# A change to a kernel

A Trainium2 kernel in raw Bass. Each change is traced through the code before it is run; then its result is given, and at the end why.

## The inputs

From the reference program:

~~~python
D_MODEL = 1024
BATCH = 1
SEQ = 512
DEPTH = 1
DEC_BATCH = 8
DEC_SEQ = 1
PAST_LEN = 4096
PAGE_SIZE = 128
MIX_WIDTH = D_MODEL
POOL_WIDTH = MIX_WIDTH // 2
POOL_WINDOWS = (2, 4, 8, 16)
POOL_GROUPS = len(POOL_WINDOWS)
POOL_GROUP_DIM = POOL_WIDTH // POOL_GROUPS
POOL_BUF = max(POOL_WINDOWS) - 1
SSD_WIDTH = MIX_WIDTH - POOL_WIDTH
SSD_HEAD_DIM = 64
SSD_HEADS = SSD_WIDTH // SSD_HEAD_DIM
SSD_GROUPS = 2
SSD_STATE = 64
SSD_CONV = 4
SSD_CHUNK = 128
SSD_BC = SSD_GROUPS * SSD_STATE
CONV_DIM = SSD_WIDTH + 2 * SSD_BC
IN_DIM = POOL_WIDTH + SSD_WIDTH + CONV_DIM + SSD_HEADS
N_EXPERT_GROUPS = 4
EXPERTS_PER_GROUP = 8
EXPERT_TOP_K = 2
EXPERT_FF = 256
PLE_DIM = 256
EPS = 1e-6
kernel_name = 'hybrid_pool_ssd_hmoe_step'
~~~

The reference program's inputs, by name, type and shape:

~~~text
x_prompt: float32 [1, 512, 1024]
x_sample: float32 [8, 1, 1024]
p_prompt: float32 [1, 1, 512, 256]
p_sample: float32 [1, 8, 1, 256]
state_pool: float32 [1, 8, 15, 512]
state_conv: float32 [1, 8, 3, 768]
state_ssm: float32 [1, 8, 8, 64, 64]
norm_mix: float32 [1, 1024]
w_in: float32 [1, 1024, 1800]
pool_lin_w: float32 [1, 4, 128, 128]
pool_lin_b: float32 [1, 4, 128]
pool_scale: float32 [1, 512]
conv_w: float32 [1, 4, 768]
conv_b: float32 [1, 768]
dt_bias: float32 [1, 8]
a_log: float32 [1, 8]
d_skip: float32 [1, 8]
ssd_norm: float32 [1, 512]
w_out: float32 [1, 1024, 1024]
norm_ffn: float32 [1, 1024]
router_grp_w: float32 [1, 1024, 4]
router_grp_b: float32 [1, 4]
router_exp_w: float32 [1, 1024, 32]
router_exp_b: float32 [1, 32]
exp_w_gate: float32 [1, 4, 8, 1024, 256]
exp_w_up: float32 [1, 4, 8, 1024, 256]
exp_w_down: float32 [1, 4, 8, 256, 1024]
norm_ple: float32 [1, 1024]
ple_gate_w: float32 [1, 1024, 1024]
ple_gate_b: float32 [1, 1024]
ple_proj_w: float32 [1, 256, 1024]
norm_final: float32 [1024]
~~~

## The kernel

This version passes the check below. Parts that the changes do not touch are left out, as marked.

~~~python
import concourse.bass as bass
from concourse import mybir
from contextlib import ExitStack
F32 = mybir.dt.float32
BF16 = mybir.dt.bfloat16
I32 = mybir.dt.int32
U32 = mybir.dt.uint32
ALU = mybir.AluOpType
ACT = mybir.ActivationFunctionType
AX = mybir.AxisListType
P = 128
D = 1024
KT = D // P
SEQ, NS = 512, 8
TOK = SEQ + NS
HALF = TOK // 2
NT = 5
ROWS = [128, 128, 128, 128, NS]
TAIL = [4, 0, 1, 2, 3]
ORDER = [0, 1, 4, 2, 3]
# ... lines 21 to 24 left out
PW, NG, WINS, BUF = 512, 4, (2, 4, 8, 16), 15
# ... lines 26 to 34 left out
NB = NE + EXTRA
U = 4
NBT = NB + 2 * U
NP_ = NBT // 2
MAIN = NE // 2
NBX = NBT - NE
HEAD = 24
HP = HEAD // 2
NGU, NDN = 7, 5
EPS = 1e-6
def gu_slot(b):
    return (b + 4) % NGU if b < HEAD else (b - HEAD) % U
def dn_slot(b):
    return b % NDN if b < HEAD else (b - HEAD) % U
LOOP_GU = [sum(gu_slot(b) == s for b in range(HEAD)) for s in range(U)]
LOOP_DN = [sum(dn_slot(b) == s for b in range(HEAD)) for s in range(U)]
GU = KT * 2 * FF
DN = 2 * D
V_MIX, V_PB, V_PS, V_CW, V_CB, V_SN, V_FFN, V_PLE, V_GFN, NV = 0, 8, 12, 16, 40, 46, 50, 58, 66, 74
C_ID, C_CAUSAL, C_BEFORE, C_ONES, C_I2, C_INV, C_POOLSEL, C_IOTA, C_TOKID, C_EPS = (
    0, 128, 256, 384, 512, 576, 640, 672, 736, 746)
NCONST = 752
H_EXP, H_ROW, NHEAD = 0, 512, 1536
def shape_constants(np):
    c = np.zeros((P, NCONST), np.float32)
    i = np.arange(P)
    c[:, C_ID:C_ID + P] = np.eye(P)
    c[:, C_CAUSAL:C_CAUSAL + P] = i[None, :] >= i[:, None]
    c[:, C_BEFORE:C_BEFORE + P] = i[:, None] < i[None, :]
    c[:, C_ONES:C_ONES + P] = 1
    c[:, C_I2:C_I2 + 64] = (i[:, None] % 64) == np.arange(64)[None, :]
    for g, w in enumerate(WINS):
        c[:, C_INV + 16 * g:C_INV + 16 * g + 16] = 1.0 / np.minimum(np.arange(16) + 1, w)
        for b in range(NS):
            for tau in range(BUF):
                c[b * BUF + tau, C_POOLSEL + 8 * g + b] = tau >= BUF + 1 - w
    c[:, C_IOTA:C_IOTA + S] = np.arange(S)
    for t in range(NT):
        for k in range(2):
            c[:, C_TOKID + 2 * t + k] = 2 * (t * P + i) + k - EMPTY
    c[:, C_EPS] = EPS
    h = np.zeros((NH, NHEAD), np.float32)
    for t in range(4):
        for p in range(P):
            h[2 * t + p // 64, H_EXP + t * P + p] = 1
    for k in range(NH):
        h[k, H_ROW + k * P:H_ROW + (k + 1) * P] = 1
    return c, h
def build(nc, a, o):
    ctx = ExitStack()
    with ctx:
        def sem(name):
            return ctx.enter_context(nc.semaphore(name))
        class Steps:
            def __init__(self, eng, own):
                self.eng, self.own, self.n = eng, own, 0
            def __call__(self, ins):
                self.n += 1
                ins.then_inc(self.own, 1)
                self.eng.wait_ge(self.own, self.n)
        top = [0]
# ... lines 96 to 129 left out
        const = at(R_const, NCONST)
        ident = const[:, C_ID:C_ID + P]
        ones = const[:, C_ONES:C_ONES + P]
        eps = const[:, C_EPS:C_EPS + 1]
        h1 = at(R_x, NT, D)
# ... lines 135 to 152 left out
        junk = at(R_g, D)
# ... lines 154 to 185 left out
        posh = at(R_pos, 2 * NT, S)
        blkx = at(R_pos + 2 * NT * S, 2 * NT, NBX)
        G = at(R_g, 2, D)
        sg = mem[S:2 * S, R_act:R_act + 2 * FF].rearrange("p (a b) -> p a b", b=FF)
        act_tok = mem[S:2 * S, R_dt:R_dt + 2 * FF].rearrange("p (a b) -> p a b", b=FF)
        actT = at(R_actT, 2, 2 * S)
        ysb = at(R_row, 2, D)
        Yg = at(R_gu, 2 * NT, D)
        yout = at(R_gu + 2 * NT * D, NT, D)
        sm = [R_small]
        def small(*shape, rows=P):
            r = at(sm[0], *shape, rows=rows)
            n = 1
            for s in shape:
                n *= s
            sm[0] += n
            assert sm[0] <= R_small + 1184
# ... lines 203 to 209 stand in the diff
        te = small(NC_, NH)
        cd = small(NC_, NH)
        xcs = small(XT, NS, TAPS)
        cprod = stmp[:, 0, 0:XT * NS * TAPS].rearrange("p (m b k) -> p m b k", b=NS, k=TAPS)
        vs = v[:, :, BUF + SEQ:BUF + TOK]
        vsum = small(NG, NS)
        cst = small(XT, 11)
        vst = small(NG, 23)
        dx = small(4, NS + 1)
        ys = small(4, NS)
        h9 = small(NS + 1, rows=NH)
        hv = small(4, rows=NH)
        rbias = small(NL)
        w_rt = small(KT, NL)
        idle = small(8)
        g_ffn = vec[:, V_GFN:V_GFN + KT]
        ss0 = small(NT)
        wgt = small(NT, 2)
        t_sq = small(NT, 2)
        t_part = small(NT)
        f_sq = small(NT, 3)
        f_part = small(NT, 2)
# ... lines 232 to 312 left out
        s_rstd_u = sem("s_rstd_u")
# ... lines 314 to 329 left out
        s_cst_T = sem("s_cst_T")
        s_cst_out = sem("s_cst_out")
        s_cst_ready = sem("s_cst_ready")
        s_diag_ready = sem("s_diag_ready")
        s_dt_exp = sem("s_dt_exp")
        s_dt_ln = sem("s_dt_ln")
        s_dt_neg = sem("s_dt_neg")
        s_dt_ready = sem("s_dt_ready")
        s_dt_u = sem("s_dt_u")
        s_dta_ready = sem("s_dta_ready")
        s_eE_done = sem("s_eE_done")
        s_eE_out = sem("s_eE_out")
        s_exp_a = sem("s_exp_a")
        s_f_T = sem("s_f_T")
        s_f_g = sem("s_f_g")
        s_f_gb = sem("s_f_gb")
        s_f_h2 = sem("s_f_h2")
# ... lines 347 to 355 stand in the diff
        s_gated = sem("s_gated")
        s_gn_done = sem("s_gn_done")
        s_gn_ln = sem("s_gn_ln")
        s_gn_out = sem("s_gn_out")
        s_h9_ready = sem("s_h9_ready")
        s_idle = sem("s_idle")
        s_inproj_done = sem("s_inproj_done")
        s_inproj_out = sem("s_inproj_out")
        s_lg_done = sem("s_lg_done")
        s_lg_out = sem("s_lg_out")
        s_m_ready = sem("s_m_ready")
        s_mixP_ready = sem("s_mixP_ready")
        s_mix_ready = sem("s_mix_ready")
        s_oh_ready = sem("s_oh_ready")
        s_outp_done = sem("s_outp_done")
        s_outp_out = sem("s_outp_out")
        s_pads = sem("s_pads")
# ... lines 373 to 379 stand in the diff
        s_rt_ready = sem("s_rt_ready")
        s_samp_done = sem("s_samp_done")
        s_scan1_done = sem("s_scan1_done")
        s_scan1_out = sem("s_scan1_out")
        s_seg_exp = sem("s_seg_exp")
        s_sg_ready = sem("s_sg_ready")
        s_sq_out = sem("s_sq_out")
        s_states_T = sem("s_states_T")
        s_states_in = sem("s_states_in")
        s_te_in = sem("s_te_in")
        s_te_ready = sem("s_te_ready")
        s_uT_ready = sem("s_uT_ready")
        s_uTr_done = sem("s_uTr_done")
        s_uTr_out = sem("s_uTr_out")
        s_u_ready = sem("s_u_ready")
        s_up_done = sem("s_up_done")
        s_vst_ready = sem("s_vst_ready")
# ... lines 397 to 417 left out
        def _(sp):
# ... lines 419 to 422 left out
            sp.dma_start(const, a["consts"]).then_inc(ld_const, 16)
            for t in range(NT):
                src = a["x_prompt"][0, t * P:(t + 1) * P, :] if t < 4 else a["x_sample"][:, 0, :]
                sp.dma_start(h1[0:ROWS[t], t, :], src).then_inc(ld_x[t], 16)
# ... lines 427 to 503 left out
            for t in TAIL:
                sp.dma_start(Yg[0:ROWS[t], 2 * t:2 * t + 2, :],
                             y_dram[2 * t * P:2 * (t * P + ROWS[t]), :].rearrange("(p k) n -> p k n", k=2)
                             ).then_inc(yg_full[t], 16)
            for i, t in enumerate(TAIL):
                rows = ROWS[t]
# ... lines 510 to 512 left out
                dst = o["y_p"][0, t * P:(t + 1) * P, :] if t < 4 else o["y_s"][:, 0, :]
                sp.dma_start(dst, yout[0:rows, t, :]).then_inc(st_out, 16)
            t = TAIL[NT - 1]
            for h in (1, 0):
                if h == 0:
                    sp.wait_ge(s_f_ya, 1)
                hh = slice(h * 512, (h + 1) * 512)
                sp.dma_start(o["y_p"][0, t * P:(t + 1) * P, hh], yout[:, t, hh]).then_inc(st_out, 16)
# ... lines 521 to 525 left out
        def _(pe):
            def transpose(dst, src, n):
                return pe.transpose(dst, src, ident[0:n, 0:n])
# ... lines 529 to 560 left out
            for t in range(NT):
                R = ROWS[t]
# ... lines 563 to 576 left out
            for g in range(NG):
                ins = pe.matmul(PS[7][:, 256 + g * NS:256 + (g + 1) * NS], spool[:, g * P:(g + 1) * P],
                                const[0:NS * BUF, C_POOLSEL + 8 * g:C_POOLSEL + 8 * g + 8], start=True, stop=True)
# ... lines 580 to 658 left out
            def mix_col(k, t):
                R = ROWS[t]
                return v[:, k, BUF + t * P:BUF + t * P + R] if k < NG else mixT[:, k, t * P:t * P + R]
            def out_product(i, h, k):
                return pe.matmul(PS[OUT_BANKS[i][h]][:, :], mix_col(k, ORDER[i]), w_out[:, k, h * 512:(h + 1) * 512],
# ... lines 664 to 715 left out
            def h_rows(i, half):
                t = ORDER[i]
                R = ROWS[t]
# ... lines 719 to 721 left out
                for q in range(4):
                    k = 4 * half + q
                    ins = transpose(PS[4 + half][:, q * P:q * P + R], h1[0:R, t, k * P:(k + 1) * P], R)
                ins.then_inc(s_uTr_done, 1)
            def route(i):
                R = ROWS[ORDER[i]]
# ... lines 728 to 751 left out
            def fill_slots(i):
                pe.wait_ge(s_pos_ready, i + 1)
                for k in range(2):
                    j = 2 * ORDER[i] + k
                    choice = oh[:, ORDER[i], k * NE:(k + 1) * NE].rearrange("p (b q) -> p q b", q=2)
# ... lines 757 to 769 left out
            def pleproj(j):
                t, h = TAIL[j // 2], j % 2
                R = ROWS[t]
# ... lines 773 to 886 left out
            def h2_rows(i):
                t = TAIL[i]
                R = ROWS[t]
                for half in range(2):
# ... lines 891 to 893 left out
                    for q in range(4):
                        k = 4 * half + q
                        ins = transpose(PS[6 + half][:, q * P:q * P + R], h1[0:R, t, k * P:(k + 1) * P], R)
# ... lines 897 to 914 left out
                    for q in range(parts):
                        for k in range(KT):
                            ins = pe.matmul(PS[4 if q else 2 * (i % 2) + h][:, 0:w], uTr[:, i % 2, k * P:(k + 1) * P],
                                            w_ple[:, k, h * 512 + q * w:h * 512 + (q + 1) * w], start=(k == 0), stop=(k == KT - 1))
                        ins.then_inc(s_f_g, 1)
                    if h == 0 and i + 1 < NT:
                        h2_rows(i + 1)
            for j in range(2 * NT - 2):
                pleproj(j)
            h2_rows(0)
            gate_samples()
            for j in range(2 * NT - 2, 2 * NT):
                pleproj(j)
            for i in range(1, NT):
                gates(i)
        @block.scalar
        def _(act):
# ... lines 932 to 945 stand in the diff
            act.dma_start(h9[:, NS:NS + 1], a["d_skip"].rearrange("a h -> h a")).then_inc(ld_hv, 16)
            act.dma_start(w_lin, a["pool_lin_w"][0].rearrange("g c d -> c g d")).then_inc(ld_lin, 16)
            act.dma_start(w_rt, a["rt"]).then_inc(ld_rt, 16)
            act.dma_start(rbias, a["rb"].to_broadcast((P, NL))).then_inc(ld_rt, 16)
            def out(j):
                kind, m, _, n = COLS[j]
                a0, b0 = PS[2 * (j % 2)], PS[2 * (j % 2) + 1]
                cut = SEQ - HALF
                act.wait_ge(s_inproj_done, j + 1)
                if kind == "xbc":
                    A(xbc[:, m, 3:3 + HALF], a0[:, 0:HALF], ACT.Copy)
                    A(xbc[:, m, 3 + HALF:3 + SEQ], b0[:, 0:cut], ACT.Copy)
                    A(xcs[:, m, :, 3], b0[:, cut:HALF], ACT.Copy).then_inc(s_inproj_out, 1)
                elif kind == "dt":
                    for q in range(4):
                        ins = A(dtw[0][:, q * (TOK // 4):(q + 1) * (TOK // 4)], a0[32 * q:32 * q + n, 0:TOK // 4],
                                ACT.Identity, bias=hv[:, 0:1])
# ... lines 963 to 1006 left out
                act.wait_ge(s_eE_done, t + 1)
                A(eE[:, t, :], PS[4 + t][:, :], ACT.Exp).then_inc(s_eE_out, 1)
            out(J_Z + 3)
            for t in range(4):
                act.wait_ge(s_gated, t + 1)
                A(zs[:, t, 0:SEQ], y[:, t, :], ACT.Square)
                A(zs[:, t, SEQ:TOK], ys[:, t, :], ACT.Square).then_inc(s_sq_out, 1)
            for g in range(2):
                act.wait_ge(s_gn_done, g + 1)
                for h in range(2):
                    A(rsg[:, g, h * HALF:(h + 1) * HALF], PS[2 * g + h][:, 0:HALF], ACT.Ln,
                      bias=eps, scale=1.0 / (2 * P)).then_inc(s_gn_ln, 1)
            act.wait_ge(s_gn_ln, 4)
            for g in range(2):
                A(rsg[:, g, :], rsg[:, g, :], ACT.Exp, scale=-0.5).then_inc(s_gn_out, 1)
            act.wait_ge(st_fin, 16)
            def half_square(i, h):
# ... lines 1024 to 1036 stand in the diff
                act.wait_ge(s_rstd_u, i + 1)
                if i >= 2:
                    act.wait_ge(u_stored[i % 2], 16 * (i // 2))
                A(row[0:R, i % 2, :], h1[0:R, t, :], ACT.Copy, scale=rstd[0:R, 5 + t:6 + t]).then_inc(s_u_ready, 1)
                act.wait_ge(s_u_ready, i + 1)
                act.dma_start(u_dram[t * P:t * P + R, :], row[0:R, i % 2, :]).then_inc(u_stored[i % 2], 16)
            for i in range(NT):
                half_square(i, 0)
                if i == NT - 1:
                    store_row(i - 1)
                half_square(i, 1)
                if i != NT - 2:
                    store_row(i)
            act.wait_ge(s_rt_a, 1)
            step(A(ex4, ex4, ACT.Exp))
            A(e21, e21, ACT.Exp).then_inc(s_rt_b, 1)
            def silu_gate(s):
                A(sg[:, s % 2, :], PS[0][0:S, 0:FF], ACT.Silu).then_inc(s_sg_ready, 1)
# ... lines 1055 to 1068 left out
            with act.Fori(0, n) as i:
                for s in range(U):
                    act.wait_ge(s_up_done, i * U + (HEAD + s + 1))
                    silu_gate(s)
                    act.wait_ge(s_Y_ready, i * U + (HEAD + s))
                    if s % 2:
                        act.wait_ge(y_written[s // 2], i * 16 + 16 * (HP // 2))
                    take_y((s - 1) % 4)
            act.wait_ge(s_Y_ready, n * U + HEAD)
            take_y(3)
            def pp_out(j):
                t, h = TAIL[j // 2], j % 2
                R = ROWS[t]
                act.wait_ge(s_pp_done, j + 1)
                A(pp[t][0:R, h * 512:(h + 1) * 512], PS[PP_BANKS[j]][0:R, :], ACT.Copy).then_inc(s_pp_out, 1)
            def norm_h2(i):
                t = TAIL[i]
                R = ROWS[t]
# ... lines 1087 to 1097 stand in the diff
                t = TAIL[i]
                lo, hi = pieces(i)[j]
                gate = Yg[0:ROWS[t], 2 * t, lo:hi]
                act.wait_ge(s_f_gb, 2 * i + j + 1)
                A(gate, gate, ACT.Sigmoid).then_inc(s_f_sig, 1)
            def square_h3(i, j):
                t = TAIL[i]
# ... lines 1105 to 1158 stand in the diff
            step = Steps(pool, own_pool)
            pool.dma_start(sconv, a["state_conv"][0].rearrange("b r c -> (b r) c")).then_inc(ld_state_c, 16)
            pool.dma_start(spool, a["state_pool"][0].rearrange("b r c -> (b r) c")).then_inc(ld_state_p, 16)
# ... lines 1162 to 1167 stand in the diff
            pool.wait_ge(s_states_in, 1)
            for g in range(NG):
                src = v[:, g, :]
                for q in range(g + 1):
                    dst = win[q % 2][:, 0:SEQ + BUF]
                    sh = 1 << q
                    lo = 2 * sh - 1
                    step(pool.tensor_tensor(dst[:, lo:], src[:, lo:SEQ + BUF], src[:, lo - sh:SEQ + BUF - sh], ALU.add))
                    src = dst
                first, rest = src[:, BUF:BUF + 16], src[:, BUF + 16:BUF + SEQ]
                pool.tensor_tensor(first, first, const[:, C_INV + 16 * g:C_INV + 16 * g + 16], ALU.mult)
                pool.tensor_scalar(rest, rest, 1.0 / WINS[g], None, ALU.mult)
                step(pool.tensor_tensor(vsum[:, g, :], vsum[:, g, :], vs[:, g, :], ALU.add))
                step(pool.tensor_scalar(vsum[:, g, :], vsum[:, g, :], 1.0 / WINS[g], None, ALU.mult))
                pool.tensor_tensor(vs[:, g, :], vsum[:, g, :], vs[:, g, :], ALU.subtract)
                step(pool.tensor_tensor(v[:, g, BUF:BUF + SEQ], src[:, BUF:BUF + SEQ], v[:, g, BUF:BUF + SEQ], ALU.subtract))
                if g == 0:
                    pool.tensor_copy(idle[:, 4:5], idle[:, 1:2]).then_inc(s_vst_ready, 1)
                pool.tensor_copy(idle[:, 3:4], idle[:, 2:3]).then_inc(s_m_ready, 1)
                pool.wait_ge(s_m_ready, g + 1)
            pool.wait_ge(s_inproj_out, XT)
            pool.tensor_copy(cst[:, :, 0:3], xbc[:, :, SEQ:SEQ + 3])
            pool.tensor_copy(cst[:, :, 3:11], xcs[:, :, :, 3]).then_inc(s_cst_ready, 1)
            pool.wait_ge(s_scan1_out, 17)
            pool.wait_ge(ld_hs, 64)
            def bn(view):
                return view.rearrange("p (b n) -> p b n", n=NST)
            for t in range(4):
                step(pool.tensor_tensor(bn(hs[:, t]), bn(hs[:, t]), dx[:, t, 0:NS].unsqueeze(2).to_broadcast((P, NS, NST)), ALU.mult))
                step(pool.tensor_tensor(bn(stmp[:, 0]), bn(BC[:, t // 2]), xdtT[:, t, SEQ:TOK].unsqueeze(2).to_broadcast((P, NS, NST)), ALU.mult))
                step(pool.tensor_tensor(hs[:, t], hs[:, t], stmp[:, 0], ALU.add))
                if t >= 1:
# ... lines 1200 to 1206 stand in the diff
            pool.wait_ge(u_stored[1], 32)
            def idle_step(before):
                pool.wait_ge(s_idle, before)
                pool.tensor_tensor(idle[:, 0:1], idle[:, 1:2], idle[:, 2:3], ALU.add).then_inc(s_idle, 1)
            pool.tensor_tensor(idle[:, 0:1], idle[:, 1:2], idle[:, 2:3], ALU.add).then_inc(s_idle, 1)
            def gather(q, idx):
                pool.indirect_dma_start(G[:, q, :], None, u_dram, bass.IndirectOffsetOnAxis(ap=idx, axis=0),
                                        bounds_check=TOK - 1, oob_is_err=False).then_inc(g_full[q], 16)
            def scatter(q, idx):
                pool.indirect_dma_start(y_dram, bass.IndirectOffsetOnAxis(ap=idx, axis=0), ysb[:, q, :], None,
                                        bounds_check=2 * TOK - 1, oob_is_err=False).then_inc(y_written[q], 16)
            for p in range(2):
                gather(p, idx_all[:, p:p + 1])
            for p in range(HP + 1):
                if p >= 2:
                    pool.wait_ge(s_ysb_free, 2 * p - 2)
                    scatter(p % 2, out_all[:, p - 2:p - 1])
                pool.wait_ge(s_T_done, 2 * p + 2)
                pool.wait_ge(g_full[p % 2], 16 * (p // 2 + 1))
                gather(p % 2, idx_all[:, p + 2:p + 3])
            pool.wait_ge(s_rt_ready, 1)
            n = pool.value_load(nloop[0:1, 0:1], min_val=(NE - HEAD) // U, max_val=(NB - HEAD) // U)
            with pool.Fori(0, n) as i:
                for q in range(2):
                    pool.wait_ge(s_ysb_free, i * U + (HEAD + 2 * q))
                    idle_step(i * 12 + (6 * q + 1))
                    pool.tensor_copy(out_i[q][:, :], out_all[:, bass.ds(i * 2 + (HP - 1 + q), 1)]).then_inc(s_idle, 1)
                    idle_step(i * 12 + (6 * q + 3))
                    scatter((q + 1) % 2, out_i[q][:, 0:1])
                    pool.wait_ge(s_T_done, i * U + (HEAD + 2 + 2 * q + 2))
                    pool.wait_ge(g_full[(q + 1) % 2], i * 16 + 16 * ((HP + 1 + q) // 2 + 1))
                    idle_step(i * 12 + (6 * q + 4))
                    pool.tensor_copy(idx_i[q][:, :], idx_all[:, bass.ds(i * 2 + (HP + 3 + q), 1)]).then_inc(s_idle, 1)
                    idle_step(i * 12 + (6 * q + 6))
                    gather((q + 1) % 2, idx_i[q][:, 0:1])
            pool.wait_ge(s_ysb_free, n * U + HEAD)
            idle_step(n * 12 + 1)
# ... lines 1244 to 1249 stand in the diff
            tt, ts, stt = dve.tensor_tensor, dve.tensor_scalar, dve.scalar_tensor_tensor
            def last(ins, signal, count):
                ins.then_inc(signal, 1)
                dve.wait_ge(signal, count)
            def tiles(bank, n=4):
                return bank.rearrange("p (c l) -> p c l", l=bank.shape[1] // n)
            def gains(col, k, n, m):
                return vec[:, col + k:col + k + n].unsqueeze(2).to_broadcast((P, n, m))
            dve.wait_ge(ld_vec, 16)
            for k in range(KT):
                if k % 4 == 0:
                    dve.wait_ge(ld_xT[k // 4], 16)
                ts(xg[:, k, :], xg[:, k, :], vec[:, V_MIX + k:V_MIX + k + 1], None, ALU.mult).then_inc(s_xg_ready, 1)
            dve.wait_ge(ld_const, 16)
# ... lines 1264 to 1270 stand in the diff
            last(dve.tensor_copy(rstd_b[:, SEQ:TOK], PS[5][:, 0:NS]), s_rb_out, 1)
            def take_v(j):
                banks = [(0, 1), (2, 3), (6, 7), (4, 5)][j]
                dve.wait_ge(s_inproj_done, j + 1)
                for h in range(2):
                    hh = slice(h * HALF, (h + 1) * HALF)
                    ins = tt(v[:, j, BUF + h * HALF:BUF + (h + 1) * HALF], PS[banks[h]][:, 0:HALF], rstd_b[:, hh], ALU.mult)
                ins.then_inc(s_v_out, 1)
            take_v(0)
            take_v(1)
            dve.wait_ge(s_xg_ready, KT)
            for k in range(KT):
                ins = tt(aT[:, k, :], xg[:, k, :], rstd_b, ALU.mult)
            ins.then_inc(s_aT_ready, 1)
            take_v(2)
            take_v(3)
            dve.wait_ge(s_pads, 1)
# ... lines 1288 to 1307 left out
            last(ts(u, e, 1.0, None, ALU.add), s_dt_u, 1)
            step(stt(neg, u, -1.0, e, ALU.add, ALU.subtract))
            step(dve.reciprocal(dt, u))
# ... lines 1311 to 1316 left out
            last(ts(dta, dt, hv[:, 3:4], None, ALU.mult), s_dta_ready, 1)
# ... lines 1318 to 1320 left out
            last(ins, s_dt_ready, 1)
            dve.wait_ge(s_conv_out, XT + 1)
            i2 = const[:, C_I2:C_I2 + NST].unsqueeze(1).to_broadcast((P, NS, NST))
# ... lines 1324 to 1333 left out
            for t in range(4):
                dve.wait_ge(s_scan1_done, t + 1)
                for h in range(2):
                    hh = slice(h * HALF, (h + 1) * HALF)
                    ins = tt(xdtT[:, t, hh], PS[4 + 2 * (t % 2) + h][:, 0:HALF], xc[:, t, hh], ALU.mult)
# ... lines 1339 to 1343 left out
            causal = const[:, C_CAUSAL:C_CAUSAL + P].unsqueeze(1).to_broadcast((P, NC_, P))
# ... lines 1345 to 1369 left out
            def head_scores(h):
                dve.wait_ge(s_seg_exp, h + 1)
                last(tt(M[:, h, :], seg[:, h % 2, :], Gm[:, h // 4, :], ALU.mult), s_M_ready, h + 1)
# ... lines 1373 to 1390 left out
            last(dve.tensor_copy(H[:, 0, :], PS[4][:, :]), s_S_out, 1)
            for c in range(1, NC_):
# ... lines 1393 to 1395 left out
                last(tt(H[:, c, :], H[:, c, :], PS[4 + c][:, :], ALU.add), s_S_out, c + 1)
            dve.wait_ge(s_eE_out, 4)
            for t in range(4):
# ... lines 1399 to 1405 left out
                last(tt(eE[:, t, P:SEQ], PS[4 + t][:, P:SEQ], eE[:, t, P:SEQ], ALU.mult), s_Y_out, t + 1)
# ... lines 1407 to 1411 left out
                last(tt(ys[:, t, :], ys[:, t, :], zs[:, t, SEQ:TOK], ALU.mult), s_gated, t + 1)
# ... lines 1413 to 1417 left out
            def residual(i, h):
                t = ORDER[i]
                R = ROWS[t]
                dve.wait_ge(s_outp_done, 2 * i + h + 1)
                if t < 4:
                    hh = slice(h * 512, (h + 1) * 512)
                    ins = tt(h1[0:R, t, hh], PS[OUT_BANKS[i][h]][:, :], h1[0:R, t, hh], ALU.add)
                else:
                    for q in range(2 * h, 2 * h + 2):
                        qq = slice(q * (D // 4), (q + 1) * (D // 4))
                        ins = tt(h1[0:R, t, qq], PS[OUT_BANKS[i][h]][32 * q:32 * q + NS, 0:D // 4], h1[0:R, t, qq], ALU.add)
                ins.then_inc(s_outp_out, 1)
            def take_rows(bank, slot, R, half, gain_col, signal):
                tt(uTr[:, slot, :].rearrange("p (k c) -> p k c", c=P)[:, 4 * half:4 * half + 4, 0:R],
                   tiles(bank[:, :])[:, :, 0:R], gains(gain_col, 4 * half, 4, R), ALU.mult).then_inc(signal, 1)
            def take_h(i, half):
                if i >= 2:
                    dve.wait_ge(s_lg_done, i - 1)
                dve.wait_ge(s_uTr_done, 2 * i + half + 1)
                take_rows(PS[4 + half], i % 2, ROWS[ORDER[i]], half, V_FFN, s_uTr_out)
            iota = const[:, C_IOTA:C_IOTA + NE]
            iota_s = const[:, C_IOTA:C_IOTA + S]
# ... lines 1440 to 1447 stand in the diff
                t = ORDER[i]
                R = ROWS[t]
                step(dve.max(gmax[:, t, :], L[:, t, 0:8]))
                step(dve.max_index(gidx[:, t, :], gmax[:, t, :], L[:, t, 0:8]))
                step(dve.tensor_copy(gf[:, t:t + 1], gidx[:, t, 0:1]))
                step(ts(m4[:, t, :], iota[:, 0:4], gf[:, t:t + 1], None, ALU.is_equal))
                t48 = tmp[:, t, 0:NE].rearrange("p (g e) -> p g e", g=4)
                step(tt(t48, L[:, t, 8:NL].rearrange("p (g e) -> p g e", g=4),
                        m4[:, t, :].unsqueeze(2).to_broadcast((P, 4, 8)), ALU.mult))
                step(dve.tensor_reduce(es[:, t, :], t48.rearrange("p g e -> p e g"), AX.X, ALU.add))
                step(dve.max(ev[:, t, :], es[:, t, :]))
                step(dve.max_index(eidx[:, t, :], ev[:, t, :], es[:, t, :]))
                step(dve.tensor_copy(eid[:, t, :], eidx[:, t, 0:2]))
                step(stt(eid[:, t, :], gf[:, t:t + 1].to_broadcast((P, 2)), 8.0, eid[:, t, :], ALU.mult, ALU.add))
                step(tt(oh[0:R, t, :].rearrange("p (k e) -> p k e", e=NE), iota[0:R, :].unsqueeze(1).to_broadcast((R, 2, NE)),
                        eid[0:R, t, :].unsqueeze(2).to_broadcast((R, 2, NE)), ALU.is_equal))
                tt(ohs[:, i * NE:(i + 1) * NE], oh[:, t, 0:NE], oh[:, t, NE:2 * NE], ALU.add).then_inc(s_oh_ready, 1)
            def rank(i):
                t = ORDER[i]
# ... lines 1467 to 1471 left out
                for k in range(2):
                    j = 2 * t + k
                    ins = ts(posh[:, j, :], iota_s, rk[:, t, k:k + 1], const[:, C_TOKID + j:C_TOKID + j + 1],
# ... lines 1475 to 1480 left out
            dve.tensor_copy(bef, const[:, C_BEFORE:C_BEFORE + P])
# ... lines 1482 to 1525 left out
            last(ts(ovn, PS[7][:, NT * NE:(NT + 1) * NE], float(S - 1), None, ALU.add), s_cnt_taken, 1)
# ... lines 1527 to 1546 left out
            tt(blkx, blkx, const[:, C_TOKID:C_TOKID + 2 * NT].unsqueeze(2).to_broadcast((P, 2 * NT, NBX)), ALU.mult
# ... lines 1548 to 1551 left out
            step(dve.reciprocal(wgt[:, :, 0], gw))
# ... lines 1553 to 1592 left out
                    dve.wait_ge(s_sg_ready, i * U + (HEAD + s + 1))
                    gate_act(s)
                    dve.wait_ge(s_T_done, i * U + (HEAD + s + 3))
                    take_pair((s // 2 + 1) % 2, s % 2)
                    dve.wait_ge(s_actT_done, i * U + (HEAD + s + 1))
                    take_act(s)
            def combine(i):
                t = TAIL[i]
                R = ROWS[t]
                dve.wait_ge(yg_full[t], 16)
                for h in range(2):
                    hh = slice(h * 512, (h + 1) * 512)
                    half = h1[0:R, t, hh]
                    step(stt(half, Yg[0:R, 2 * t, hh], wgt[0:R, t, 0:1], half, ALU.mult, ALU.add))
                    stt(half, Yg[0:R, 2 * t + 1, hh], wgt[0:R, t, 1:2], half, ALU.mult, ALU.add).then_inc(s_f_h2, 1)
            def take_h2_rows(i):
                if i >= 2:
                    dve.wait_ge(s_f_g, 2 * (i - 1))
# ... lines 1611 to 1627 stand in the diff
                else:
                    for q in range(2 * j, 2 * j + 2):
                        qq = slice(q * (D // 4), (q + 1) * (D // 4))
                        ins = stt(Yg[0:NS, 2 * t, qq], PS[0][32 * q:32 * q + NS, 0:D // 4], scale, bple[0:NS, qq], ALU.mult, ALU.add)
                ins.then_inc(s_f_gb, 1)
            def apply_gate(i, j):
                t = TAIL[i]
                R = ROWS[t]
                lo, hi = pieces[j] if i == NT - 1 else (512 * j, 512 * j + 512)
                gate = Yg[0:R, 2 * t, lo:hi]
                dve.wait_ge(s_f_sig, 2 * i + j + 1)
                step(tt(gate, gate, pp[t][0:R, lo:hi], ALU.mult))
                last(tt(h1[0:R, t, lo:hi], h1[0:R, t, lo:hi], gate, ALU.add), s_f_h3, 2 * i + j + 1)
            def finish(i):
# ... lines 1642 to 1695 stand in the diff
        "exp_w_gate", "exp_w_up", "exp_w_down", "ple_gate_w", "ple_gate_b", "ple_proj_w", "norm_final"]
_OUTS = [("y_p", (1, SEQ, D)), ("y_s", (NS, 1, D)), ("pool_p", (1, 1, BUF, PW)), ("conv_p", (1, 1, TAPS - 1, CONV)),
         ("ssm_p", (1, 1, NH, HD, NST)), ("pool_s", (1, NS, BUF, PW)), ("conv_s", (1, NS, TAPS - 1, CONV)),
         ("ssm_s", (1, NS, NH, HD, NST))]
def kernel(**inputs):
    import numpy as np
    import concourse.bacc as bacc
    from concourse.bass_utils import run_bass_kernel_spmd
    nc = bacc.Bacc("TRN2", target_bir_lowering=False, num_devices=1, dynamic_dma_scratch_size=4096)
    arrays = {f"in_{name}": np.ascontiguousarray(inputs[name]) for name in _INS}
    for name in ("exp_w_gate", "exp_w_up", "exp_w_down"):
        w = arrays[f"in_{name}"]
        arrays[f"in_{name}"] = w.reshape(NE, w.shape[3], w.shape[4])
    x = np.concatenate([inputs["x_prompt"][0], inputs["x_sample"][:, 0]])
    arrays["in_xT"] = np.ascontiguousarray(x.reshape(TOK, KT, P).transpose(2, 1, 0))
    w = inputs["w_in"][0].reshape(KT, P, IN_DIM).transpose(1, 0, 2)
    for name, lo, hi in [("w_v", 0, PW), ("w_x", 2 * PW, IN_DIM), ("w_z", PW, 2 * PW)]:
        arrays[f"in_{name}"] = np.ascontiguousarray(w[:, :, lo:hi])
# ... lines 1714 to 1733 left out
~~~

## The check

Each version is built for the chip and then run in the instruction-level simulator with its race detector on. The run must end, and the outputs must be finite and agree with the reference within bounds. A version can fail by a data race, a semaphore race, a deadlock, NaN or inf, wrong values, a read of memory that it has not written, or a refusal by the build. The simulator fills memory that was never written with NaN and refuses most reads of bytes that still belong to an earlier tile.

## Change 1, to the kernel above

~~~diff
--- before.py
+++ after.py
@@ -203,7 +203,6 @@
             return r
         vec = small(NV)
         ss = small(24)
-        rms_ = small(24)
         rstd = small(24)
         acsT = small(NC_, NH)
         RL = small(NC_, NH)
@@ -347,9 +346,9 @@
         s_f_h3 = sem("s_f_h3")
         s_f_r2 = sem("s_f_r2")
         s_f_rstd = sem("s_f_rstd")
+        s_f_sq3 = sem("s_f_sq3")
         s_f_sig = sem("s_f_sig")
         s_f_ya = sem("s_f_ya")
-        s_f_r3 = sem("s_f_r3")
         s_f_vT = sem("s_f_vT")
         s_f_y = sem("s_f_y")
         s_fin_out = sem("s_fin_out")
@@ -373,7 +372,7 @@
         s_pool_done = sem("s_pool_done")
         s_pp_done = sem("s_pp_done")
         s_pp_out = sem("s_pp_out")
-        s_r_rstd = sem("s_r_rstd")
+        s_squares = sem("s_squares")
         s_rstd_x = sem("s_rstd_x")
         s_rt_a = sem("s_rt_a")
         s_rt_b = sem("s_rt_b")
@@ -932,14 +931,12 @@
             step = Steps(act, own_act)
             A = act.activation
             act.dma_start(vec, a["vec"]).then_inc(ld_vec, 16)
-            def rms(t, src, j, squares, ready):
-                R = ROWS[t]
-                step(A(squares[0:R, :], src, ACT.Square, accum_out=ss[0:R, j:j + 1]))
-                A(rms_[0:R, j:j + 1], ss[0:R, j:j + 1], ACT.Sqrt, bias=eps[0:R, :], scale=1.0 / D).then_inc(ready, 1)
+            root_d = 1.0 / D ** 0.5
             act.wait_ge(ld_const, 16)
             for t in range(NT):
                 act.wait_ge(ld_x[t], 16)
-                rms(t, h1[0:ROWS[t], t, :], t, junk, s_rstd_x)
+                A(junk[0:ROWS[t], :], h1[0:ROWS[t], t, :], ACT.Square, scale=root_d,
+                  accum_out=ss[0:ROWS[t], t:t + 1]).then_inc(s_squares, 1)
             act.dma_start(headc, a["heads"]).then_inc(ld_head, 16)
             act.dma_start(hv[:, 0:1], a["dt_bias"].rearrange("a h -> h a")).then_inc(ld_hv, 16)
             act.dma_start(hv[:, 1:2], a["a_log"].rearrange("a h -> h a")).then_inc(ld_hv, 16)
@@ -1024,13 +1021,13 @@
                 t = ORDER[i]
                 R = ROWS[t]
                 act.wait_ge(s_outp_out, 2 * i + h + 1)
-                step(A(junk[0:R, h * 512:(h + 1) * 512], h1[0:R, t, h * 512:(h + 1) * 512], ACT.Square,
-                       accum_out=ss[0:R, 5 + 2 * i + h:6 + 2 * i + h]))
+                squares = A(junk[0:R, h * 512:(h + 1) * 512], h1[0:R, t, h * 512:(h + 1) * 512], ACT.Square, scale=root_d,
+                            accum_out=ss[0:R, 5 + 2 * i + h:6 + 2 * i + h])
                 if h == 0:
-                    step(A(ss0[0:R, i:i + 1], ss[0:R, 5 + 2 * i:6 + 2 * i], ACT.Identity, bias=eps[0:R, :], scale=1.0 / D))
+                    step(squares)
+                    step(A(ss0[0:R, i:i + 1], ss[0:R, 5 + 2 * i:6 + 2 * i], ACT.Identity, bias=eps[0:R, :]))
                 else:
-                    A(rms_[0:R, 5 + t:6 + t], ss[0:R, 6 + 2 * i:7 + 2 * i], ACT.Sqrt, bias=ss0[0:R, i:i + 1], scale=1.0 / D
-                      ).then_inc(s_r_rstd, 1)
+                    squares.then_inc(s_squares, 1)
             def store_row(i):
                 t = ORDER[i]
                 R = ROWS[t]
@@ -1087,11 +1084,11 @@
                 for h in range(2):
                     hh = slice(h * 512, (h + 1) * 512)
                     act.wait_ge(s_f_h2, 2 * i + h + 1)
-                    step(A(yout[0:R, t, hh], h1[0:R, t, hh], ACT.Square, accum_out=t_sq[0:R, i, h:h + 1]))
+                    squares = A(yout[0:R, t, hh], h1[0:R, t, hh], ACT.Square, scale=root_d, accum_out=t_sq[0:R, i, h:h + 1])
                     if h == 0:
-                        step(A(t_part[0:R, i:i + 1], t_sq[0:R, i, 0:1], ACT.Identity, bias=eps[0:R, :], scale=1.0 / D))
-                A(rms_[0:R, 10 + t:11 + t], t_sq[0:R, i, 1:2], ACT.Sqrt, bias=t_part[0:R, i:i + 1], scale=1.0 / D
-                  ).then_inc(s_f_rstd, 1)
+                        step(squares)
+                        step(A(t_part[0:R, i:i + 1], t_sq[0:R, i, 0:1], ACT.Identity, bias=eps[0:R, :]))
+                squares.then_inc(s_squares, 1)
             def pieces(i):
                 return [(0, 512), (512, 1024)] if i < NT - 1 else [(0, 512), (512, 768), (768, 1024)]
             def sigmoid(i, j):
@@ -1105,54 +1102,41 @@
                 R = ROWS[t]
                 lo, hi = pieces(i)[j]
                 act.wait_ge(s_f_h3, 2 * i + j + 1)
-                step(A(Yg[0:R, 2 * t + 1, lo:hi], h1[0:R, t, lo:hi], ACT.Square, accum_out=f_sq[0:R, i, j:j + 1]))
+                squares = A(Yg[0:R, 2 * t + 1, lo:hi], h1[0:R, t, lo:hi], ACT.Square, scale=root_d,
+                            accum_out=f_sq[0:R, i, j:j + 1])
                 if j < len(pieces(i)) - 1:
-                    step(A(f_part[0:R, i, j:j + 1], f_sq[0:R, i, j:j + 1], ACT.Identity, scale=1.0 / D,
+                    step(squares)
+                    step(A(f_part[0:R, i, j:j + 1], f_sq[0:R, i, j:j + 1], ACT.Identity,
                            bias=f_part[0:R, i, j - 1:j] if j else eps[0:R, :]))
-            def root_h3(i):
-                t = TAIL[i]
-                R = ROWS[t]
-                j = len(pieces(i)) - 1
-                A(rms_[0:R, 15 + t:16 + t], f_sq[0:R, i, j:j + 1], ACT.Sqrt, bias=f_part[0:R, i, j - 1:j], scale=1.0 / D
-                  ).then_inc(s_f_r2, 1)
+                else:
+                    squares.then_inc(s_f_sq3, 1)
             for j in range(2 * NT - 2):
                 pp_out(j)
-            A(rms_[:, 20:21], eps, ACT.Sqrt)
+            A(t_sq[:, 0, 0:1], eps, ACT.Sigmoid)
             norm_h2(0)
             norm_h2(1)
             for j in range(2 * NT - 2, 2 * NT):
                 pp_out(j)
-            for i in range(2, NT):
-                norm_h2(i)
+            norm_h2(2)
             sigmoid(0, 0)
             sigmoid(0, 1)
+            norm_h2(3)
             sigmoid(1, 0)
             square_h3(0, 0)
             square_h3(0, 1)
-            sigmoid(1, 1)
-            sigmoid(2, 0)
-            square_h3(1, 0)
-            square_h3(1, 1)
-            sigmoid(2, 1)
-            sigmoid(3, 0)
-            square_h3(2, 0)
-            square_h3(2, 1)
-            for i in range(3):
-                root_h3(i)
-            sigmoid(3, 1)
-            square_h3(3, 0)
-            square_h3(3, 1)
-            sigmoid(4, 0)
-            root_h3(3)
-            square_h3(4, 0)
-            sigmoid(4, 1)
+            norm_h2(4)
+            for i in range(1, NT):
+                sigmoid(i, 1)
+                if i + 1 < NT:
+                    sigmoid(i + 1, 0)
+                square_h3(i, 0)
+                if i + 1 < NT:
+                    square_h3(i, 1)
             sigmoid(4, 2)
-            A(rms_[:, 20:21], eps, ACT.Sqrt)
             square_h3(4, 1)
             square_h3(4, 2)
-            root_h3(4)
             t = TAIL[NT - 1]
-            act.wait_ge(s_f_r3, 1)
+            act.wait_ge(s_f_r2, NT)
             A(yout[:, t, 0:512], yout[:, t, 0:512], ACT.Copy, scale=rstd[:, 15 + t:16 + t]).then_inc(s_f_ya, 1)
         @block.gpsimd
         def _(pool):
@@ -1162,6 +1146,12 @@
             step(pool.memset(idle[:, :], 0.0))
             pool.memset(xbc[:, :, 0:TAPS - 1], 0.0)
             pool.memset(v[:, :, 0:BUF], 0.0).then_inc(s_pads, 1)
+            def inverse_root(R, dst, mean, part, ready):
+                pool.tensor_scalar(rstd[0:R, dst:dst + 1], mean, part, -0.5, ALU.add, ALU.pow).then_inc(ready, 1)
+            for t in range(NT):
+                R = ROWS[t]
+                pool.wait_ge(s_squares, t + 1)
+                inverse_root(R, t, ss[0:R, t:t + 1], EPS, s_rstd_x)
             pool.wait_ge(s_v_out, NG)
             pool.tensor_copy(vst[:, :, 0:BUF], v[:, :, SEQ:SEQ + BUF])
             step(pool.tensor_copy(vst[:, :, BUF:23], vs))
@@ -1200,7 +1190,10 @@
                     pool.wait_ge(s_ys_out, t)
                 pool.tensor_tensor(stmp[:, 1], hs[:, t], BC[:, 2 + t // 2], ALU.mult).then_inc(s_samp_done, 1)
             pool.wait_ge(st_fin, 16)
-            pool.wait_ge(s_r_rstd, NT)
+            for i in range(NT):
+                R = ROWS[ORDER[i]]
+                pool.wait_ge(s_squares, NT + i + 1)
+                inverse_root(R, 5 + ORDER[i], ss[0:R, 6 + 2 * i:7 + 2 * i], ss0[0:R, i:i + 1], s_rstd_u)
             step(pool.memset(G, 0.0))
             pool.wait_ge(s_tab_ready, 1)
             pool.wait_ge(u_stored[0], 48)
@@ -1244,6 +1237,15 @@
             pool.tensor_copy(out_i[0][:, :], out_all[:, bass.ds(n * 2 + (HP - 1), 1)]).then_inc(s_idle, 1)
             idle_step(n * 12 + 3)
             scatter(1, out_i[0][:, 0:1])
+            for i in range(NT):
+                R = ROWS[TAIL[i]]
+                pool.wait_ge(s_squares, 2 * NT + i + 1)
+                inverse_root(R, 10 + TAIL[i], t_sq[0:R, i, 1:2], t_part[0:R, i:i + 1], s_f_rstd)
+            for i in range(NT):
+                R = ROWS[TAIL[i]]
+                j = 2 if i == NT - 1 else 1
+                pool.wait_ge(s_f_sq3, i + 1)
+                inverse_root(R, 15 + TAIL[i], f_sq[0:R, i, j:j + 1], f_part[0:R, i, j - 1:j], s_f_r2)
         @block.vector
         def _(dve):
             step = Steps(dve, own_dve)
@@ -1264,7 +1266,6 @@
             for t in range(NT):
                 R = ROWS[t]
                 dve.wait_ge(s_rstd_x, t + 1)
-                step(dve.reciprocal(rstd[0:R, t:t + 1], rms_[0:R, t:t + 1]))
                 ts(rdiag[0:R, t, 0:R], ident[0:R, 0:R], rstd[0:R, t:t + 1], None, ALU.mult).then_inc(s_rdiag_ready, 1)
             dve.wait_ge(s_rb_done, 1)
             dve.tensor_copy(rstd_b[:, 0:SEQ], PS[4][:, :])
@@ -1440,8 +1441,7 @@
             def take_logits(i):
                 t = ORDER[i]
                 R = ROWS[t]
-                dve.wait_ge(s_r_rstd, i + 1)
-                last(dve.reciprocal(rstd[0:R, 5 + t:6 + t], rms_[0:R, 5 + t:6 + t]), s_rstd_u, i + 1)
+                dve.wait_ge(s_rstd_u, i + 1)
                 dve.wait_ge(s_lg_done, i + 1)
                 last(stt(L[0:R, t, :], PS[6][0:R, i * NL:(i + 1) * NL], rstd[0:R, 5 + t:6 + t], rbias[0:R, :], ALU.mult, ALU.add), s_lg_out, i + 1)
             def choose(i):
@@ -1611,17 +1611,13 @@
                 for half in range(2):
                     dve.wait_ge(s_f_T, 2 * i + half + 1)
                     take_rows(PS[6 + half], i % 2, ROWS[TAIL[i]], half, V_PLE, s_f_vT)
-            def inverse(i):
-                t = TAIL[i]
-                R = ROWS[t]
-                dve.wait_ge(s_f_rstd, i + 1)
-                step(dve.reciprocal(rstd[0:R, 10 + t:11 + t], rms_[0:R, 10 + t:11 + t]))
             pieces = [(0, 512), (512, 768), (768, 1024)]
             def gate_sum(i, j):
                 t = TAIL[i]
                 R = ROWS[t]
                 scale = rstd[0:R, 10 + t:11 + t]
                 lo, hi = pieces[j] if i == NT - 1 else (512 * j, 512 * j + 512)
+                dve.wait_ge(s_f_rstd, i + 1)
                 dve.wait_ge(s_f_g, 2 * i + j + 1)
                 if t < 4:
                     ins = stt(Yg[:, 2 * t, lo:hi], PS[2 * (i % 2) + j if j < 2 else 4][:, 0:hi - lo], scale, bple[:, lo:hi], ALU.mult, ALU.add)
@@ -1642,54 +1638,48 @@
                 t = TAIL[i]
                 R = ROWS[t]
                 dve.wait_ge(s_f_r2, i + 1)
-                step(dve.reciprocal(rstd[0:R, 15 + t:16 + t], rms_[0:R, 15 + t:16 + t]))
                 stt(yout[0:R, t, :], h1[0:R, t, :], rstd[0:R, 15 + t:16 + t], bfin[0:R, :], ALU.mult, ALU.mult).then_inc(s_f_y, 1)
             combine(0)
             combine(1)
             take_h2_rows(0)
             take_h2_rows(1)
-            inverse(0)
             combine(2)
             dve.wait_ge(ld_bias, 32)
             gate_sum(0, 0)
             gate_sum(0, 1)
-            inverse(1)
             combine(3)
             gate_sum(1, 0)
+            apply_gate(0, 0)
+            apply_gate(0, 1)
             take_h2_rows(2)
             combine(4)
-            inverse(2)
             gate_sum(1, 1)
-            inverse(3)
-            apply_gate(0, 0)
-            apply_gate(0, 1)
+            apply_gate(1, 0)
+            finish(0)
             gate_sum(2, 0)
             take_h2_rows(3)
-            apply_gate(1, 0)
             apply_gate(1, 1)
             gate_sum(2, 1)
-            inverse(4)
+            apply_gate(2, 0)
+            finish(1)
             gate_sum(3, 0)
             take_h2_rows(4)
-            apply_gate(2, 0)
             apply_gate(2, 1)
             gate_sum(3, 1)
-            for i in range(3):
-                finish(i)
             apply_gate(3, 0)
+            finish(2)
             apply_gate(3, 1)
             gate_sum(4, 0)
             apply_gate(4, 0)
             finish(3)
+            t = TAIL[NT - 1]
             gate_sum(4, 1)
-            t = TAIL[NT - 1]
             tt(yout[:, t, 0:512], h1[:, t, 0:512], bfin[:, 0:512], ALU.mult)
+            gate_sum(4, 2)
             apply_gate(4, 1)
-            gate_sum(4, 2)
             apply_gate(4, 2)
             step(tt(yout[:, t, 512:1024], h1[:, t, 512:1024], bfin[:, 512:1024], ALU.mult))
             dve.wait_ge(s_f_r2, NT)
-            last(dve.reciprocal(rstd[:, 15 + t:16 + t], rms_[:, 15 + t:16 + t]), s_f_r3, 1)
             ts(yout[:, t, 512:1024], yout[:, t, 512:1024], rstd[:, 15 + t:16 + t], None, ALU.mult).then_inc(s_f_y, 1)
 _INS = ["x_prompt", "x_sample", "state_pool", "state_conv", "state_ssm", "pool_lin_w",
         "dt_bias", "a_log", "d_skip", "w_out",
~~~

### Trace

1. The diff, hunk by hunk.
- `rms_` (24 columns) goes; later `small` buffers move down.
- Semaphores: `s_r_rstd`, `s_f_r3` out; `s_squares`, `s_f_sq3` in. Net count unchanged.
- ACT start: five `Square` into `junk`, scale `root_d`, accumulating in `ss[t]`, no `step`.
- `half_square`: `Sqrt` gone; the h=1 square increments `s_squares`.
- `norm_h2`: same form, with `t_sq` and `t_part`.
- `square_h3`: same form, last piece on `s_f_sq3`; the tail order is new; a dummy `Sigmoid` writes `t_sq[:, 0, 0:1]`.
- Pool: `inverse_root` (add, pow) at four places, writing `rstd` columns 0-4, 5-9, 10-14, 15-19.
- DVE: reciprocals gone, `gate_sum` waits on `s_f_rstd`, tail reordered.

2. Arithmetic. `Square` computes (x·D^-0.5)², so its sum is the mean square. With h=0, `ss0` = part + eps, and Pool forms (second part + `ss0`)^-0.5. The first phase uses (`ss` + EPS)^-0.5. For i=4 in the tail, `f_part[4,0]` = piece 0 + eps, `f_part[4,1]` = piece 1 + `f_part[4,0]`, and Pool adds `f_sq[4,2]` to `f_part[.., 1:2]` (j=2, so j-1=1). For i<4, j=1 uses `f_part[i,0]`. The divisor is applied exactly once in every path.

3. Legality of the Pool operands. All of them are SBUF fp32 `[R,1]` with R = 128 or 8, starting at partition 0. The scalars are EPS or a `[R,1]` pointer, then -0.5. No PSUM operand appears. Whether `ALU.pow` is accepted on Pool the Trainium skill does not say; the printed lines show no conflict.

4. Counts of `s_squares`: initial tiles 1..5, `half_square(i,1)` gives 6..10, `norm_h2(i)` gives 11..15. Pool waits t+1, `NT + i + 1`, `2 * NT + i + 1`: 1..5, 6..10, 11..15. ACT alone increments it. `ss[6+2i]` runs from 6 to 14 and matches the h=1 target `5 + 2*i + h`. Destination `5 + ORDER[i]` matches the readers' `5 + t`.

5. Is `ss0` complete when Pool reads it? Its `Identity` is under `step`, so ACT waits for it before the h=1 square whose increment releases Pool. `t_part` and `f_part` have the same shape. Ordered.

6. Does dropping `step` let `junk` writes collide? Tiles 0..4 all write `junk[0:R, :]`, and no instruction reads it. ScalarE is a strict FIFO queue per the skill's TensorE page, but that concerns issue; it is no completion fence for a dependent read. Here there are only overwrites of dead data by one pipelined engine, and the accumulators differ per tile. In `half_square` the h=1 square of i and that of i+1 have the stepped h=0 square between them. Whether the detector objects to back-to-back overwrites by one engine is not shown. This remains a small risk.

7. `G` aliases `junk`, both at `R_g`. Pool waits for `s_squares` 10 before `memset(G, 0.0)`; that is the last junk write's own completion. The earlier squares stand ahead of it on ACT, and the h=0 ones are stepped. Closed.

8. Middle phase, possible cycle. `store_row(0)` waits `s_rstd_u` 1, which needs `s_squares` 6, already given by `half_square(0,1)`. `store_row(3)` runs after `half_square(4,0)` and needs `s_squares` 9 from `half_square(3,1)`. Pool reaches its loop after `st_fin` 16, which ACT also awaits before these squares. Pool waits `u_stored` only after the roots. No cycle. `take_logits` waits `s_rstd_u` i+1 before reading `rstd`.

9. First phase. Pool stands at `s_squares` 1 after the `s_pads` increment and before `s_v_out`. DVE needs `s_rstd_x` before `take_v`; Pool supplies it without any DVE input. Runs.

10. Tail, first trips. ACT `norm_h2(0)`, `norm_h2(1)` give 11, 12, and Pool gives `s_f_rstd` 1, 2. DVE: combine 0,1, rows 0,1, combine 2, gate_sum(0,*). ACT `norm_h2(2)` needs `s_f_h2` 6 from combine(2), which precedes those gate sums. `sigmoid(0,*)` needs `s_f_gb` 1, 2. `norm_h2(3)` needs `s_f_h2` 8: combine(3) follows gate_sum(0,1) and needs no sigmoid. `sigmoid(1,0)` needs gb 3 from gate_sum(1,0), using `s_f_rstd` 2. apply_gate(0,*) gives h3 1, 2 for `square_h3(0,*)`.

11. Pool computes all five `s_f_rstd` roots before any `s_f_r2`. Can finish(0) block `norm_h2(4)`? That norm needs `s_f_h2` 10 from combine(4), which precedes finish(0) in DVE order. ACT reaches the norm after `square_h3(0,1)`, satisfied by apply_gate(0,1). So 15 arrives, Pool then passes its wait for `s_f_sq3` 1, and finish(0) goes on.

12. Middle trip. DVE gate_sum(1,1) is ahead of finish(0), so `sigmoid(1,1)` has gb 4; gate_sum(2,0) follows, giving gb 5 for `sigmoid(2,0)`. apply_gate(1,0) gives h3 3, apply_gate(1,1) waits `s_f_sig` 4 and gives h3 4; `square_h3(1,1)` gives sq3 2. apply_gate(2,0) waits sig 5, issued before the squares. finish(1) takes r2 2. gate_sum(3,0) (gb 7) serves `sigmoid(3,0)`; finish(2) waits sq3 3 from h3 6, given by apply_gate(2,1). No cycle.

13. Last trip. `sigmoid(3,1)` takes gb 8; apply_gate(3,1) precedes gate_sum(4,0), gb 9, for `sigmoid(4,0)`. `square_h3(3,1)` takes h3 8 and frees finish(3). gate_sum(4,1), gate_sum(4,2) give gb 10, 11; ACT goes sigmoid 10, square h3 9, sigmoid 11, squares h3 10, 11, then `s_f_sq3` 5. Pool gives r2 5. PE's inner waits are left out; its gate inputs (`s_f_h2`, `s_f_vT`, `s_f_gb`) still come in the same relative order, and each row take comes before the gate sum needing it.

14. `s_f_r3` is gone: is DVE's write of `yout[:, t, 0:512]` ordered before ACT's final Copy? The `tt` precedes apply_gate(4,1), whose later stepped instructions complete behind it. ACT's square waits for h3 11, and r2 5 follows. Ordered through the intermediate DVE completions. Against ACT's earlier scratch write of the same `yout`, gate_sum(4,0) waits `s_f_rstd` 5, which follows the last norm square. The Copy's `rstd` column comes from Pool under the same r2 5.

15. Earlier `apply_gate(0,*)` writes `h1`. PE transposes of that tile precede `s_f_g` 2, taken by gate_sum(0,1); ACT's norm read precedes `s_f_rstd` 1. Both are waited for. apply_gate(4,0) follows take_h2_rows(4) and `s_f_rstd` 5.

16. The dummy writes `t_sq[:, 0, 0:1]` on ACT ahead of the accumulator write of `norm_h2(0)` to the same cell; one reader, on ACT, after `step(squares)`. Same kind of overwrite as step 6.

17. Weighing. No count, value or cycle fault appears. The riskiest new access is ACT's final Copy of `yout` without `s_f_r3`; `act.wait_ge(s_f_r2, NT)` closes it through the `s_f_h3` 11 chain. Residual doubt lies in `pow` on Pool and the unfenced ACT overwrites. The version is expected to pass.

Verdict before the run: it passes the check (chance of passing: 84 in 100).

### Result

The version was refused by the build.

~~~text
AssertionError: tensor_scalar on nc.gpsimd: op0=add and op1=pow must each be one of bypass, add, subtract, mult, max, min, is_equal, is_gt, is_ge, is_le, is_lt, the Pool engine's TENSOR_SCALAR op set (neuron-cc: NCC_IXCG966 "Instruction engine check failed (Pool)"; a bit-vector op pair is a Vector-engine-only form there, NCC_IBIR766). not_equal and the bit-vector ops run on nc.vector.tensor_scalar; divide, pow, mod and abs_max on neither engine's tensor_scalar
  line 1721, in kernel: build(nc, a, o)
  line 1141, in build: @block.gpsimd
  line 1154, in _: inverse_root(R, t, ss[0:R, t:t + 1], EPS, s_rstd_x)
  line 1150, in inverse_root: pool.tensor_scalar(rstd[0:R, dst:dst + 1], mean, part, -0.5, ALU.add, ALU.pow).then_inc(ready, 1)
~~~

## Trying a fix

The build refuses `tensor_scalar` on `nc.gpsimd` with op0=add, op1=pow: Pool's set ends at the arithmetic and comparison operations listed, and pow is on neither engine's `tensor_scalar`. The lines are `inverse_root` and its first call, for `s_rstd_x`; the added definition sets it off, and the calls for `s_rstd_u`, `s_f_rstd` and `s_f_r2` share it. Moving it to `dve` would meet the same refusal. A repair has to form (mean + part)^-0.5 otherwise. ScalarE's printed `ACT.Ln`, then `ACT.Exp` with scale -0.5, does so without `rms_` or DVE reciprocals. All four calls move there, each behind a wait on its square's completion. Pool keeps one wait, on ten `s_squares`, before clearing `G` over `junk`. The dummy Sigmoid of step 16 gains a wait against its overwrite.

~~~diff
--- before.py
+++ after.py
@@ -933,4 +933,8 @@
             act.dma_start(vec, a["vec"]).then_inc(ld_vec, 16)
             root_d = 1.0 / D ** 0.5
+            def inverse_root(R, dst, mean, part, ready):
+                r = rstd[0:R, dst:dst + 1]
+                step(A(r, mean, ACT.Ln, bias=part))
+                A(r, r, ACT.Exp, scale=-0.5).then_inc(ready, 1)
             act.wait_ge(ld_const, 16)
             for t in range(NT):
@@ -938,4 +942,6 @@
                 A(junk[0:ROWS[t], :], h1[0:ROWS[t], t, :], ACT.Square, scale=root_d,
                   accum_out=ss[0:ROWS[t], t:t + 1]).then_inc(s_squares, 1)
+                act.wait_ge(s_squares, t + 1)
+                inverse_root(ROWS[t], t, ss[0:ROWS[t], t:t + 1], eps[0:ROWS[t], :], s_rstd_x)
             act.dma_start(headc, a["heads"]).then_inc(ld_head, 16)
             act.dma_start(hv[:, 0:1], a["dt_bias"].rearrange("a h -> h a")).then_inc(ld_hv, 16)
@@ -1029,4 +1035,6 @@
                 else:
                     squares.then_inc(s_squares, 1)
+                    act.wait_ge(s_squares, NT + i + 1)
+                    inverse_root(R, 5 + t, ss[0:R, 6 + 2 * i:7 + 2 * i], ss0[0:R, i:i + 1], s_rstd_u)
             def store_row(i):
                 t = ORDER[i]
@@ -1090,4 +1098,6 @@
                         step(A(t_part[0:R, i:i + 1], t_sq[0:R, i, 0:1], ACT.Identity, bias=eps[0:R, :]))
                 squares.then_inc(s_squares, 1)
+                act.wait_ge(s_squares, 2 * NT + i + 1)
+                inverse_root(R, 10 + t, t_sq[0:R, i, 1:2], t_part[0:R, i:i + 1], s_f_rstd)
             def pieces(i):
                 return [(0, 512), (512, 1024)] if i < NT - 1 else [(0, 512), (512, 768), (768, 1024)]
@@ -1111,7 +1121,9 @@
                 else:
                     squares.then_inc(s_f_sq3, 1)
+                    act.wait_ge(s_f_sq3, i + 1)
+                    inverse_root(R, 15 + t, f_sq[0:R, i, j:j + 1], f_part[0:R, i, j - 1:j], s_f_r2)
             for j in range(2 * NT - 2):
                 pp_out(j)
-            A(t_sq[:, 0, 0:1], eps, ACT.Sigmoid)
+            step(A(t_sq[:, 0, 0:1], eps, ACT.Sigmoid))
             norm_h2(0)
             norm_h2(1)
@@ -1147,10 +1159,4 @@
             pool.memset(xbc[:, :, 0:TAPS - 1], 0.0)
             pool.memset(v[:, :, 0:BUF], 0.0).then_inc(s_pads, 1)
-            def inverse_root(R, dst, mean, part, ready):
-                pool.tensor_scalar(rstd[0:R, dst:dst + 1], mean, part, -0.5, ALU.add, ALU.pow).then_inc(ready, 1)
-            for t in range(NT):
-                R = ROWS[t]
-                pool.wait_ge(s_squares, t + 1)
-                inverse_root(R, t, ss[0:R, t:t + 1], EPS, s_rstd_x)
             pool.wait_ge(s_v_out, NG)
             pool.tensor_copy(vst[:, :, 0:BUF], v[:, :, SEQ:SEQ + BUF])
@@ -1191,8 +1197,5 @@
                 pool.tensor_tensor(stmp[:, 1], hs[:, t], BC[:, 2 + t // 2], ALU.mult).then_inc(s_samp_done, 1)
             pool.wait_ge(st_fin, 16)
-            for i in range(NT):
-                R = ROWS[ORDER[i]]
-                pool.wait_ge(s_squares, NT + i + 1)
-                inverse_root(R, 5 + ORDER[i], ss[0:R, 6 + 2 * i:7 + 2 * i], ss0[0:R, i:i + 1], s_rstd_u)
+            pool.wait_ge(s_squares, 2 * NT)
             step(pool.memset(G, 0.0))
             pool.wait_ge(s_tab_ready, 1)
@@ -1238,13 +1241,4 @@
             idle_step(n * 12 + 3)
             scatter(1, out_i[0][:, 0:1])
-            for i in range(NT):
-                R = ROWS[TAIL[i]]
-                pool.wait_ge(s_squares, 2 * NT + i + 1)
-                inverse_root(R, 10 + TAIL[i], t_sq[0:R, i, 1:2], t_part[0:R, i:i + 1], s_f_rstd)
-            for i in range(NT):
-                R = ROWS[TAIL[i]]
-                j = 2 if i == NT - 1 else 1
-                pool.wait_ge(s_f_sq3, i + 1)
-                inverse_root(R, 15 + TAIL[i], f_sq[0:R, i, j:j + 1], f_part[0:R, i, j - 1:j], s_f_r2)
         @block.vector
         def _(dve):
~~~

No pow remains, and both replacement functions already occur in the kernel. Every square, logarithm and exponential is fenced, and the four ready semaphores still receive five increments each, in the readers' order. Pool's wait for ten squares protects `junk`. ScalarE signals itself only through earlier instructions, so no cycle is added. The risks are rounding in logarithm and exponential near a routing tie, and a race in the reordered tail that the build refusal hid. Neither appears likely. Chance of passing: 84 in 100.

The patched version passed the check.

The run confirms that no refused op is left and that the order and values pass in the simulator; it was not run on a chip. The patch cures the fault but gives up Pool's inverse roots, which return to ScalarE between its squares. The wait on the dummy `Sigmoid` was not tested alone. "Every square, logarithm and exponential is fenced" is too wide: `inverse_root` itself puts no wait behind its exponential. In the printed lines ScalarE waits for `s_rstd_u` and `s_f_r2` only before its own reads, and not for `s_rstd_x` or `s_f_rstd`; VectorE waits for each of the four before it reads its `rstd` columns.

## Why change 1 failed

The deciding rule comes from the message: each op of a `tensor_scalar` must belong to the set of the engine that issues it. Operand shapes, memory and semaphore counts play no part. Before the change these lines were safe because the root was split over two accepted forms, `ACT.Sqrt` on ScalarE and `dve.reciprocal` on VectorE.

On a chip. The build refuses this version, so no program exists and nothing reaches a chip.

The trace in hindsight. Step 3 went wrong. It named the right instruction and asked whether `ALU.pow` is accepted on Pool, then ended with "the printed lines show no conflict". That closed a question of op legality on the absence of a rule, after checking only memory, dtype and shape. The printed code gave a warning, though no proof: every other printed Pool `tensor_scalar` uses only `ALU.mult`, so `ALU.pow` was a new op in that form. Step 17 kept `pow` as residual doubt but ranked the final Copy of `yout` as the riskiest access and forecast a pass.

Step 7 rests on queue position ("stand ahead of it on ACT"). The count is the firmer reason: `s_squares` at 10 needs five initial squares and five h=1 squares, while the h=0 squares are stepped. Steps 6 and 16 leave same-engine overwrites undecided, and the build stopped before they could be run. The patched version waits after each of those squares and after the dummy `Sigmoid`, so its pass does not tell whether the unfenced overwrites would have been accepted.

To carry over. When a change brings a new ALU op into an instruction form, check that op against the op set of that engine and that form, as the message does here for `pow` in Pool's `tensor_scalar`. Legal operands, memory and shapes do not answer that question.
